# A change to a kernel

A Trainium2 kernel in Tile. Each change is traced through the code before it is run; then its result is given, and at the end why.

## The inputs

From the reference program:

~~~python
D_MODEL = 2048
BATCH = 1
SEQ = 256
DEPTH = 2
N_A_LAYERS = DEPTH // 2
N_B_LAYERS = DEPTH - N_A_LAYERS
MEM_LEN = 256
MEM_HEADS = 4
MEM_HEAD_DIM = 128
MEM_WIDTH = MEM_HEADS * MEM_HEAD_DIM
MIX_WIDTH = D_MODEL
POOL_WIDTH = MIX_WIDTH - MEM_WIDTH
POOL_WINDOWS = (2, 4, 8, 16)
N_POOL_GROUPS = len(POOL_WINDOWS)
POOL_GROUP = POOL_WIDTH // N_POOL_GROUPS
DIFF_HEAD_DIM = 64
DIFF_V_DIM = 2 * DIFF_HEAD_DIM
DIFF_HEADS = POOL_WIDTH // DIFF_V_DIM
DIFF_QK_WIDTH = DIFF_HEADS * DIFF_HEAD_DIM
DIFF_V_WIDTH = DIFF_HEADS * DIFF_V_DIM
KV_WIDTH = 2 * DIFF_QK_WIDTH + DIFF_V_WIDTH
ROPE_THETA = 500000.0
ROPE_DIM = DIFF_HEAD_DIM // 4
D_FF = 4 * D_MODEL
Q_BLOCK = 128
EPS = 1e-6
NEG_INF = -1e30
kernel_name = 'yoco_pool_diffattn_memory_hybrid'
_drawn_inputs = setup_inputs
def setup_inputs(seed: int = 0) -> dict:
    key = jax.random.key(seed)
    ks = jax.random.split(key, 20)
    f32 = jnp.float32
    def nrm(k, shape, scale):
        return jax.random.normal(k, shape, f32) * scale
    def gain(k, shape, noise=0.02):
        return 1.0 + noise * jax.random.normal(k, shape, f32)
    return {
        'x': nrm(ks[0], (BATCH, SEQ, D_MODEL), 1.0),
        'mem': nrm(ks[1], (BATCH, MEM_LEN, D_MODEL), 1.0),
        'mix_norm': gain(ks[2], (DEPTH, D_MODEL)),
        'w_in': nrm(ks[3], (DEPTH, D_MODEL, MIX_WIDTH), D_MODEL ** -0.5),
        'w_out': nrm(ks[4], (DEPTH, MIX_WIDTH, D_MODEL), 0.5 * MIX_WIDTH ** -0.5),
        'mem_norm': gain(ks[5], (DEPTH, D_MODEL)),
        'w_mem_kv': nrm(ks[6], (DEPTH, D_MODEL, 2 * MEM_WIDTH), D_MODEL ** -0.5),
        'mem_q_norm': gain(ks[7], (DEPTH, MEM_HEAD_DIM)),
        'mem_k_norm': gain(ks[8], (DEPTH, MEM_HEAD_DIM)),
        'ffn_norm': gain(ks[9], (DEPTH, D_MODEL)),
        'w_ff1': nrm(ks[10], (DEPTH, D_MODEL, D_FF), D_MODEL ** -0.5),
        'w_ff2': nrm(ks[11], (DEPTH, D_FF, D_MODEL), 0.5 * D_FF ** -0.5),
        'pool_w': nrm(ks[12], (N_A_LAYERS, N_POOL_GROUPS, POOL_GROUP, POOL_GROUP), POOL_GROUP ** -0.5),
        'pool_scale': gain(ks[13], (N_A_LAYERS, POOL_WIDTH), 0.1),
        'kv_norm': gain(ks[14], (D_MODEL,)),
        'w_kv': nrm(ks[15], (D_MODEL, KV_WIDTH), D_MODEL ** -0.5),
        'k_norm': gain(ks[16], (DIFF_HEAD_DIM,)),
        'q_norm': gain(ks[17], (N_B_LAYERS, DIFF_HEAD_DIM)),
        'diff_lambda': nrm(ks[18], (N_B_LAYERS, 4, DIFF_HEAD_DIM), 0.1),
        'subln_norm': gain(ks[19], (N_B_LAYERS, DIFF_V_DIM)),
    }
def setup_inputs(seed=0):
    import zlib
    import numpy as np
    out = dict(_drawn_inputs(seed))
    spreads = {}
    factors = {'mix_norm': 6.318,
     'mem_norm': 8.0,
     'mem_q_norm': 8.0,
     'mem_k_norm': 8.0,
     'ffn_norm': 3.539,
     'kv_norm': 8.0,
     'k_norm': 8.0,
     'q_norm': 8.0,
     'subln_norm': 8.0}
    for name, (base, spread) in spreads.items():
        noise = np.random.default_rng([zlib.crc32(name.encode()), seed]).standard_normal(out[name].shape)
        drawn = base * np.exp(spread * noise) if base else spread * noise
        out[name] = __import__('jax').numpy.asarray(drawn.astype(out[name].dtype))
    for name, factor in factors.items():
        out[name] = (out[name] * factor).astype(out[name].dtype)
    return out
~~~

## The kernel

This version passes the check below. Parts that the changes do not touch are left out, as marked.

~~~python
import math
from contextlib import ExitStack
import numpy as np
import concourse.bass as bass
import concourse.tile as tile
from concourse import mybir
from concourse._compat import with_exitstack
F32 = mybir.dt.float32
F32R = mybir.dt.float32r
BF16 = mybir.dt.bfloat16
AF = mybir.ActivationFunctionType
ALU = mybir.AluOpType
AX = mybir.AxisListType
PSUM = bass.MemoryType.PSUM
P = 128
T = 256
NK = 16
HEADS = 12
EPS = 1e-6
LAM_INIT = 0.8 - 0.6 * math.exp(-0.3)
NH = 725
NBLK = 5800
SLOTS, AHEAD, LOADS, KOFF, RAWS = 6, 3, 3, 2, 4
LAG = 4
CN = 0.5 ** (1.0 / 3.0)
LNC = math.log(CN)
G_MIX, G_MEM, G_FFN, G_KV = 0, 32, 64, 96
G_PS, G_MQ, G_MK, G_QN, G_KN, G_SUB = 112, 124, 126, 128, 129, 130
G_QR, G_KR = 131, 163
NPAR = 195
C_ID, C_MASK, C_COS, C_SIN, C_INV = 0, 128, 256, 288, 320
NCST = 336
NLAM = 256
WIN = (2, 4, 8, 16)
class Nothing:
    def _same(self, *a, **k):
        return self
    __call__ = __getattr__ = __getitem__ = __enter__ = _same
    __add__ = __radd__ = __sub__ = __rsub__ = __mul__ = __rmul__ = __floordiv__ = __neg__ = _same
    def __exit__(self, *a):
        return False
class Plan:
    def __init__(self):
        self.entries = []
        self.npos = 0
        self.jobs = []
        self.slabs = []
        self.whole = set()
# ... lines 49 to 70 left out
        rows = sorted(self.loads, key=lambda r: r[0] == "N" and 8 * r[1] + 8 > self.npos)
        self.row = {r: h for h, r in enumerate(rows)}
        of = {}
# ... lines 74 to 80 left out
class Feed:
    def __init__(self, nc, wst, wpool, rows, plan, dry):
        self.nc, self.wst, self.wpool, self.rows = nc, wst, wpool, rows
# ... lines 84 to 87 left out
        self.raw = {}
# ... lines 89 to 91 left out
        if not dry:
            self.hi = wpool.tile([P, SLOTS * 512], F32R, name="hi_ring")
            self.lo = wpool.tile([P, SLOTS * 512], F32R, name="lo_ring")
            self.busy = [False] * (SLOTS + 2)
            self.at = 0
    def load(self, upto):
        while self.lp < min(upto, len(self.plan.loads)):
# ... lines 99 to 101 left out
            if r[0] == "N":
                n = min(1024, (self.plan.npos - 8 * r[1]) * P)
                t = self.wpool.tile([P, 1024], F32, tag="raw", bufs=RAWS, name=f"raw{h}")
            else:
                t = self.rows.tile([P, 1024], F32, tag="rows", bufs=3, name=f"slab{h}")
# ... lines 107 to 123 left out
        self.at = a + n
# ... lines 125 to 169 left out
    def fill(self, job):
        i = self.plan.where[job]
        while self.pp < min(i + 1 + AHEAD, len(self.plan.prep)):
            if not self._prepare(self.plan.prep[self.pp]):
                assert self.pp > i
                break
            self.pp += 1
    def free(self, job):
        for i in self.split.pop(job)[2]:
            self.busy[i] = False
    def skip(self, what):
        if self.dry:
            self.plan.entries.append(what)
        self.pos += what[4]
# ... lines 184 to 201 left out
    def block(self, what):
        hi, lo = self.quad(what)
        s = slice(self.pos % 4 * P, self.pos % 4 * P + P)
        return hi[:, s], lo[:, s]
    def used(self, n=1):
        self.pos += n
        if self.dry:
            self.plan.npos = self.pos
        elif (self.pos - 1) // 8 in self.plan.whole:
            if self.pos % 8 == 0:
                self.free(("R", self.pos // 8 - 1))
        elif self.pos % 4 == 0:
            self.free(("N", self.pos // 4 - 1))
    def slab(self, rows):
        if self.dry:
            self.plan.slabs.append(rows)
        self.slab_no += 1
        return self.slab_no - 1
    def job(self, n, j):
        job = ("S", n, j)
        if self.dry:
            self.plan.jobs.append(job)
            return Nothing(), Nothing()
        self.fill(job)
        return self.split[job][:2]
    def job_used(self, n, j):
        if not self.dry:
            self.free(("S", n, j))
# ... lines 230 to 249 left out
def trunk(ctx: ExitStack, tc: tile.TileContext, *args):
    plan = Plan()
    none = Nothing()
    program(none, none, plan, True, *[none] * len(args))
    plan.close()
    program(ctx, tc, plan, False, *args)
    return plan.order
def program(ctx, tc, plan, dry, xT, memT, par, lam, cst, wst, yT):
    nc = tc.nc
    cp = ctx.enter_context(tc.tile_pool(name="cp", bufs=1))
    sp = ctx.enter_context(tc.tile_pool(name="sp", bufs=1))
    wp = ctx.enter_context(tc.tile_pool(name="wp", bufs=1))
    tp = ctx.enter_context(tc.tile_pool(name="tp", bufs=1))
    vp = ctx.enter_context(tc.tile_pool(name="vp", bufs=1))
    pp = ctx.enter_context(tc.tile_pool(name="pp", bufs=1, space=PSUM))
# ... lines 265 to 269 left out
    def at(d, fn, rank=0):
        pend.setdefault(now[0] + d, []).append((rank, fn))
    def tick():
        now[0] += 1
        for _, fn in sorted(pend.pop(now[0], []), key=lambda r: r[0]):
            fn()
    def flush():
        while pend:
            tick()
    def vt(name):
        return vp.tile([P, T], F32, tag="v", bufs=6, name=name)
    def bk(tag, name, shape=(P, 512)):
        return pp.tile(list(shape), F32, tag=tag, bufs=1, name=name)
    turnm = [0]
    def mmt(name):
        turnm[0] += 1
        return bk(f"m{(turnm[0] - 1) % 3}", name)
    def stt(out, a, s, b, op0, op1, **kw):
        nc.vector.scalar_tensor_tensor(out=out, in0=a, scalar=s, in1=b, op0=op0, op1=op1, **kw)
    param = cp.tile([P, NPAR], F32, name="param")
    const = cp.tile([P, NCST - P], F32, name="const")
    idr = cp.tile([P, P], F32R, name="idr")
    memraw = sp.tile([P, NK, T], F32, tag="S1", name="memraw")
    resid = sp.tile([P, NK, T], F32, name="resid")
    nc.scalar.dma_start(param, par)
    cp.tile([P, 8], F32, name="gap")
    def load_mem(k, n):
        nc.sync.dma_start(memraw[:, k : k + n, :], memT[:, k : k + n, :])
    def load_x(k, n):
        nc.sync.dma_start(resid[:, k : k + n, :], xT[:, k : k + n, :])
# ... lines 300 to 310 left out
    ones_d = cp.tile([P, P], F32, name="ones_d")
    ones_h = cp.tile([P, 2], F32, name="ones_h")
    eps = cp.tile([P, 1], F32, name="eps")
    lnc = cp.tile([P, 1], F32, name="lnc")
# ... lines 315 to 318 left out
    warm = pp.tile([P, P], F32, tag="st", bufs=1, name="warm")
    for _ in range(10):
        nc.tensor.matmul(warm, ones_d, ones_d, start=True, stop=True)
    def gcol(c):
        return param[:, c : c + 1]
    def rsqrt(out, mean):
        l = vt("rs_l")
        nc.scalar.activation(l, mean, AF.Ln, bias=eps)
        h = vt("rs_h")
        nc.scalar.activation(h, l, AF.Exp, bias=lnc, scale=-0.5)
        t = vt("rs_t")
        nc.scalar.activation(t, h, AF.Square)
        t2 = vt("rs_t2")
        stt(t2, mean, EPS, t, ALU.add, ALU.mult)
        stt(out, t2, 3.0 * CN * CN, h, ALU.subtract, ALU.mult, reverse0=True)
    def rough(lns, n):
        w = [cp.tile([P, 16], F32, tag="w8", bufs=8, name="rc")[:, :n] for _ in range(2)]
        for c, v, kw in lns:
            nc.scalar.activation(w[0][:, c], v, AF.Ln, **kw)
        nc.scalar.activation(w[1], w[0], AF.Exp, bias=lnc, scale=-0.5)
        return w[1]
    def rsqrt_cols(out, v, h=None):
        n = v.shape[-1]
        if h is None:
            h = rough([(slice(0, n), v, {})], n)
        w = [cp.tile([P, 16], F32, tag="w8", bufs=8, name="rc")[:, :n] for _ in range(2)]
        nc.vector.tensor_mul(w[0], h, h)
        nc.vector.tensor_mul(w[1], w[0], v)
        stt(out, w[1], 3.0 * CN * CN, h, ALU.subtract, ALU.mult, reverse0=True)
    def stat(name):
        return pp.tile([P, T], F32, tag="st", bufs=1, name=name)
    def split_gain(dst, src, g):
        nc.scalar.activation(dst[:, 0:T], src, AF.Copy, scale=g)
        stt(dst[:, T : 2 * T], src, g, dst[:, 0:T].bitcast(F32), ALU.mult, ALU.subtract)
    def split_plain(dst, src):
        nc.scalar.copy(dst[:, 0:T], src)
        nc.vector.tensor_sub(dst[:, T : 2 * T], src, dst[:, 0:T].bitcast(F32))
    def a_part(ps, w, l, n, ks, xs, first=True, last=True):
        ks = list(ks)
        i = 0
        while i < len(ks):
            two = []
            for k in ks[i : i + (1 if feed.pos % 2 else 2)]:
                two.append((i, k, *feed.block((w, l, k, n, 1))))
                feed.used()
                i += 1
            for j, k, hi, lo in two:
                nc.tensor.matmul(ps, hi, xs[:, k, :], start=first and j == 0, stop=False)
            for j, k, hi, lo in two:
                nc.tensor.matmul(
                    ps[:, T : 2 * T], lo, xs[:, k, 0:T], start=False,
                    stop=last and j == len(ks) - 1,
                )
            if feed.pos % 4 == 0:
                tick()
    def c_tile(ps, w, l, n, ks, xs):
        for i, k in enumerate(ks):
            hi, lo = feed.block((w, l, k, n, 1))
            nc.tensor.matmul(ps[:, 0:T], hi, xs[:, k, 0:T], start=i == 0, stop=False)
            nc.tensor.matmul(ps[:, 0:T], hi, xs[:, k, T : 2 * T], start=False, stop=False)
            nc.tensor.matmul(ps[:, 0:T], lo, xs[:, k, 0:T], start=False, stop=i == len(ks) - 1)
            feed.used()
            if feed.pos % 4 == 0:
                tick()
    def wide_step(ps, what, xs, k, i=None):
        i = k if i is None else i
        hi, lo = feed.quad(what)
        for t in range(2):
            xh = xs[:, k, t * P : t * P + P]
            xl = xs[:, k, T + t * P : T + t * P + P]
            nc.tensor.matmul(ps[t], xl, hi, start=i == 0, stop=False)
            nc.tensor.matmul(ps[t], xh, hi, start=False, stop=False)
            nc.tensor.matmul(ps[t], xh, lo, start=False, stop=i == NK - 1)
        feed.used(4)
        tick()
    def b_tile(ps, w, l, c, xs, ks=range(NK)):
        for i, k in enumerate(ks):
            wide_step(ps, (w, l, k, c, 4), xs, k, i)
    def rstd_from(name):
        st = stat("st_" + name)
        nc.tensor.matmul(st, ones_d, acc[name], start=True, stop=True)
        r = vp.tile([P, T], F32, tag="r_" + name, name="r_" + name)
        rsqrt(r, st)
        return r
    def columns(name):
        st = stat("tc_" + name)
        for i in range(2):
            nc.tensor.matmul(
                st[:, 2 * i : 2 * i + 2], acc[name][:, i * P : i * P + P], ones_d[:, 0:2],
                start=True, stop=True,
            )
        v = cp.tile([P, 2], F32, tag="m2", bufs=12, name="cv")
        nc.vector.tensor_scalar_add(v, st[:, 0:4].rearrange("p (a b) -> p a b", b=2)[:, :, 0], EPS)
        col = cp.tile([P, 2], F32, tag="c_" + name, name="c_" + name)
        rsqrt_cols(col, v)
        col2 = cp.tile([P, 2], F32, tag="d_" + name, name="d_" + name)
        nc.vector.tensor_mul(col2, col, col)
        return col, col2
    def key_rows(ps, cols, d):
        n = 512 // d
        raw = tp.tile([P, 2, 512], F32, tag="rows", bufs=3, name="krow")
        v = vp.tile([P, 2, n], F32, tag="w16", bufs=6, name="kv")
        for t in range(2):
            nc.scalar.activation(raw[:, t, :], ps[t], AF.Copy, scale=cols[0][:, t : t + 1])
            sq = tp.tile([P, 512], F32, tag="rowsq", bufs=1, name="ksq")
            nc.scalar.activation(sq, raw[:, t, :], AF.Square)
            nc.vector.tensor_reduce(
                out=v[:, t, :], in_=sq.rearrange("p (h d) -> p h d", d=d), axis=AX.X, op=ALU.add
            )
        v = v.rearrange("p t n -> p (t n)")
        nc.vector.tensor_scalar(out=v, in0=v, scalar1=1.0 / d, scalar2=EPS, op0=ALU.mult, op1=ALU.add)
        y = vp.tile([P, 2 * n], F32, tag="w16", bufs=6, name="ky")
        rsqrt_cols(y, v)
        for t in range(2):
            rows = raw[:, t, :].rearrange("p (h d) -> p h d", d=d)
            yb = y[:, t * n : t * n + n].unsqueeze(2).to_broadcast([P, n, d])
            nc.vector.tensor_mul(rows, rows, yb)
        return raw
    def query_rows(ps, cols, d):
        raw = tp.tile([P, 2, 512], F32, tag="rows", bufs=3, name="qrow")
        n = 512 // d
        v = vp.tile([P, 2 * n], F32, tag="w16", bufs=6, name="qv")
        for t in range(2):
            nc.scalar.copy(raw[:, t, :], ps[t])
            sq = tp.tile([P, 512], F32, tag="rowsq", bufs=1, name="qsq")
            nc.scalar.activation(sq, raw[:, t, :], AF.Square, scale=d ** -0.5)
            nc.vector.tensor_reduce(
                out=v[:, n * t : n * t + n], in_=sq.rearrange("p (h d) -> p h d", d=d),
                axis=AX.X, op=ALU.add,
            )
            nc.vector.tensor_scalar(
                out=v[:, n * t : n * t + n], in0=v[:, n * t : n * t + n],
                scalar1=cols[1][:, t : t + 1], scalar2=EPS, op0=ALU.mult, op1=ALU.add,
            )
        return raw, v
    def query_scale(v, cols):
        n = v.shape[-1] // 2
        y = vp.tile([P, 2 * n], F32, tag="y16", bufs=3, name="qy")
        rsqrt_cols(y, v)
        for t in range(2):
            nc.vector.tensor_scalar_mul(
                y[:, n * t : n * t + n], y[:, n * t : n * t + n], cols[0][:, t : t + 1]
            )
        return y
    def rope(raw, tabs):
        for t in range(2):
            rows = raw[:, t, :].rearrange("p (h d) -> p h d", d=64)
            c, s = (x[:, 16 * t : 16 * t + 16].unsqueeze(1) for x in tabs)
            a = cp.tile([P, 8, 16], F32, tag="rope_a", bufs=2, name="ra")
            b = vp.tile([P, 8, 16], F32, tag="rope_b", bufs=2, name="rb")
            nc.vector.tensor_mul(a, rows[:, :, 0:16], c.to_broadcast([P, 8, 16]))
            nc.vector.tensor_mul(
                b[:, :, 0:8], rows[:, :, 8:16], s[:, :, 0:8].to_broadcast([P, 8, 8])
            )
            nc.vector.tensor_mul(
                b[:, :, 8:16], rows[:, :, 0:8], s[:, :, 8:16].to_broadcast([P, 8, 8])
            )
            nc.vector.tensor_add(rows[:, :, 0:16], a, b)
    def rope_tables(g, name):
        tabs = []
        for i, c in enumerate((C_COS, C_SIN)):
            t = cp.tile([P, 32], F32, name=f"{name}{i}")
            gb = param[:, g + 16 * i : g + 16 * i + 16].unsqueeze(1).to_broadcast([P, 2, 16])
            nc.vector.tensor_mul(
                t.rearrange("p (a b) -> p a b", a=2),
                const[:, c - P : c - P + 32].rearrange("p (a b) -> p a b", a=2), gb,
            )
            tabs.append(t)
        return tabs
    def turn_rows(raw, i, dst, g):
        t4 = bk("o" if i else "t", "tr", (P, 2, T))
        for c in range(2):
            for t in range(2):
                nc.tensor.transpose(
                    t4[:, c, t * P : t * P + P], raw[:, t, (i + c) * P : (i + c) * P + P], ident
                )
        nc.scalar.activation(dst, t4, AF.Copy, scale=g)
    held = {}
    def mem_query(src, gq, cols):
        q = vt("mq")
        sq = vt("mq_sq")
        nc.scalar.activation(sq, src, AF.Square)
        nc.scalar.activation(q, src, AF.Copy, scale=gq)
        y = cp.tile([P, 2], F32, tag="m2", bufs=12, name="mq_y")
        def stats():
            st = held["t"][:, 384:388]
            for t in range(2):
                nc.tensor.matmul(
                    st[:, 2 * t : 2 * t + 2], sq[:, t * P : t * P + P], ones_h,
                    start=True, stop=True,
                )
            v2 = cp.tile([P, 2], F32, tag="m2", bufs=12, name="mq_v")
            nc.vector.tensor_mul(v2, st.rearrange("p (a b) -> p a b", b=2)[:, :, 0], cols[1])
            nc.vector.tensor_scalar_add(v2, v2, EPS)
            def scale():
                rsqrt_cols(y, v2)
                nc.vector.tensor_mul(y, y, cols[0])
            at(1, scale)
        at(2, stats, 2)
        return q, y
    def mem_head(q, y, k, v, e, pT, out, lag, tag):
        def scores():
            s = bk(tag, "ms", (P, 2, T))
            for t in range(2):
                nc.tensor.matmul(s[:, t, :], q[:, t * P : t * P + P], k, start=True, stop=True)
            m = cp.tile([P, 2], F32, tag="m2", bufs=12, name="mm_max")
            nc.vector.tensor_reduce(out=m, in_=s, axis=AX.X, op=ALU.max, negate=True)
            nc.vector.tensor_mul(m, m, y)
            z = cp.tile([P, 2], F32, tag="m2", bufs=12, name="mm_sum")
            for t in range(2):
                nc.scalar.activation(
                    e[:, t, :], s[:, t, :], AF.Exp, bias=m[:, t : t + 1], scale=y[:, t : t + 1],
                    accum_out=z[:, t : t + 1],
                )
            def norm():
                zr = cp.tile([P, 2], F32, tag="m2", bufs=12, name="mm_rec")
                nc.vector.reciprocal(zr, z)
                for t in range(2):
                    nc.vector.tensor_scalar_mul(e[:, t, :], e[:, t, :], zr[:, t : t + 1])
            at(2, norm)
        def turn():
            t4 = bk("t", "mt", (P, 2, T))
            for mb in range(2):
                for t in range(2):
                    nc.tensor.transpose(
                        t4[:, mb, t * P : t * P + P], e[:, t, mb * P : mb * P + P], ident
                    )
            nc.scalar.copy(pT, t4)
        def pv():
            o = bk("o", "mo", (P, T))
            for mb in range(2):
                nc.tensor.matmul(o, v(mb), pT[:, mb, :], start=mb == 0, stop=mb == 1)
            nc.scalar.copy(out[:, 0:T], o)
            nc.vector.tensor_sub(out[:, T : 2 * T], o, out[:, 0:T].bitcast(F32))
        at(lag, scores, 3)
        at(lag + 4, turn, 2)
        at(lag + 8, pv, 1)
    def mem_gain(l):
        g = cp.tile([P, 1], F32, tag=f"mqg{l}", name=f"mqg{l}")
        nc.vector.tensor_scalar_mul(g, gcol(G_MQ + l), 128.0 ** -0.5)
        return g
    def add_square(key, src, first, act=False):
        if first:
            acc[key] = vp.tile([P, T], F32, tag="acc", bufs=1, name="acc")
            nc.gpsimd.tensor_mul(acc[key], src, src)
            return
        sq = vt("psq")
        if act:
            nc.scalar.activation(sq, src, AF.Square)
        else:
            nc.gpsimd.tensor_mul(sq, src, src)
        nc.gpsimd.tensor_add(acc[key], acc[key], sq)
    def later_square(n):
        if n == 0:
            acc["x"] = vp.tile([P, T], F32, tag="acc", bufs=1, name="acc")
            nc.scalar.activation(acc["x"], resid[:, 0, :], AF.Square)
            return
        sq = vt("later")
        nc.scalar.activation(sq, resid[:, n, :], AF.Square)
        nc.vector.tensor_add(acc["x"], acc["x"], sq)
    def resid_add(ps, n):
        nc.vector.tensor_add(resid[:, n, :], resid[:, n, :], ps[:, 0:T])
        nc.vector.tensor_add(resid[:, n, :], resid[:, n, :], ps[:, T : 2 * T])
    def resid_done(n, splits, square=True):
        for dst, g in splits:
            split_gain(dst[:, n, :], resid[:, n, :], gcol(g + n))
        if square:
            add_square("x", resid[:, n, :], n == 0)
    def ffn(l, xs, tags, done):
        ZS, SS = 22, 5
        za = sp.tile([P, NK, 512], F32R, tag=tags[0], name=f"za{l}")
        zb = sp.tile([P, NK, 512], F32R, tag=tags[1], name=f"zb{l}")
        room = sp.tile([P, 4096], F32, tag="big", name=f"room{l}")
        feed.extra = None if dry else sp.tile([P, 2048], F32R, tag="half", name=f"slot{l}")
        feed.rows_whole = True
        pairs = [room[:, 1024 * j : 1024 * j + 1024] for j in range(3)]
        douts = [room[:, 3072 + 512 * j : 3584 + 512 * j] for j in range(2)]
        r = []
        banks = []
        made = [-1]
        whole = [0]
        ran = [0]
        downs = [0]
        def zs(j, n=1):
            s = j % ZS
            t, s = (za, s) if s < NK else (zb, s - NK)
            return t[:, s : s + n, :]
        def z(j):
            return zs(j)[:, 0, :]
        def sit(i):
            s = ZS - NK + 2 * (i % SS)
            return zb[:, s : s + 2, :].rearrange("p a c -> p (a c)")
        def both(i):
            return pairs[i % 3].rearrange("p (a c) -> p a c", a=2)
        def convert(i, late):
            y = both(i)
            u, v = y[:, :, 0:T], y[:, :, T : 2 * T]
            part = pairs[i % 3].rearrange("p (a c) -> p a c", c=P)
            a11, a21, s3, s4, a12, a22, _, s2 = (part[:, c, :] for c in range(8))
            sums = pairs[i % 3].rearrange("p (a c) -> p a c", a=2)[:, :, T : 2 * T]
            def add():
                nc.vector.tensor_add(u, u, v)
            def relu():
                stt(u, u, 0.0, r[0].unsqueeze(1).to_broadcast([P, 2, T]), ALU.max, ALU.mult)
            def square():
                nc.scalar.activation(u, u, AF.Square)
            def high():
                assert dry or (2 * i < ZS or downs[0] >= 8 * ((2 * i + 1 - ZS) // NK + 1)), i
                nc.scalar.copy(zs(2 * i, 2)[:, :, 0:T], u)
            def low():
                whole[0] = 2 * i + 2
                zz = zs(2 * i, 2)
                nc.vector.tensor_sub(zz[:, :, T : 2 * T], u, zz[:, :, 0:T].bitcast(F32))
            def combine():
                nc.vector.tensor_sub(s3, a21, a11)
                nc.vector.tensor_add(
                    part[:, 6:8, :], a22.unsqueeze(1).to_broadcast([P, 2, P]), part[:, 1:3, :]
                )
                nc.vector.tensor_sub(s4, a12, s2)
            def sums_high():
                assert dry or ran[0] > i - SS, i
                nc.scalar.copy(sit(i)[:, 0:512].rearrange("p (a c) -> p a c", a=2), sums)
            def sums_low():
                h, l = (sit(i)[:, c : c + 512].rearrange("p (a c) -> p a c", a=2) for c in (0, 512))
                nc.vector.tensor_sub(l, sums, h.bitcast(F32))
                made[0] = i
            steps = (add, relu, square, high, low, combine, sums_high, sums_low)
            for d, fn in zip(late, steps):
                at(d, fn)
        def narrow(ps, w, n, ks, src):
            for j in range(0, NK, 2):
                two = []
                for k in ks[j : j + 2]:
                    two.append((k, *feed.block((w, l, k, n, 1))))
                    feed.used()
                assert dry or w == "w_ff1" or whole[0] > ks[j + 1]
                for k, hi, lo in two:
                    nc.tensor.matmul(ps, hi, src(k), start=k == ks[0], stop=False)
                for k, hi, lo in two:
                    nc.tensor.matmul(
                        ps[:, T : 2 * T], lo, src(k)[:, 0:T], start=False, stop=k == ks[-1]
                    )
                if j % 4 == 2:
                    tick()
        def up_tile(j, ps):
            narrow(ps, "w_ff1", j, list(range(NK)), lambda k: xs[:, k, :])
            if not r:
                r.append(rstd_from("x"))
            nc.scalar.copy(pairs[j // 2 % 3][:, 512 * (j % 2) : 512 * (j % 2) + 512], ps)
            if j % 2:
                convert(j // 2, (1, 1, 2, 2, 3, 4, 5, 6) if j == 63 else (1, 2, 3, 4, 6, 7, 8, 10))
        def down_tile(q, n, ps):
            ks = list(range(q * NK, q * NK + NK))
            if l == 1 and q == 3 and n == 7:
                for k in ks:
                    hi, lo = feed.block(("w_ff2", l, k, n, 1))
                    zk = z(k)
                    nc.tensor.matmul(ps[:, 0:T], hi, zk[:, 0:T], start=k == ks[0], stop=False)
                    nc.tensor.matmul(ps[:, 0:T], hi, zk[:, T : 2 * T], start=False, stop=False)
                    nc.tensor.matmul(ps[:, 0:T], lo, zk[:, 0:T], start=False, stop=k == ks[-1])
                    feed.used()
                    if feed.pos % 4 == 0:
                        tick()
                nc.vector.tensor_add(resid[:, n, :], resid[:, n, :], ps[:, 0:T])
                done(n)
                return
            narrow(ps, "w_ff2", n, ks, z)
            dout = douts[downs[0] % 2]
            downs[0] += 1
            nc.scalar.copy(dout, ps)
            def add():
                nc.vector.tensor_add(resid[:, n, :], resid[:, n, :], dout[:, 0:T])
                nc.vector.tensor_add(resid[:, n, :], resid[:, n, :], dout[:, T : 2 * T])
                if q == 3:
                    done(n)
            at(1, add)
        def bank():
            return pp.tile([P, 512], F32, tag="st", bufs=1, name="x_bank")
# ... lines 697 to 700 left out
            def plain(c, t):
                zk = z(2 * i + c)
                return zk[:, t * P : t * P + P], zk[:, T + t * P : T + t * P + P]
            def summed(c):
                return sit(i)[:, c * P : c * P + P], sit(i)[:, 512 + c * P : 512 + c * P + P]
# ... lines 706 to 711 left out
            def run(j):
                assert dry or made[0] >= i, i
                hi, lo = feed.job(n, j)
                for c, (p, a) in enumerate(sides[j]):
                    s = slice(512 * c, 512 * c + 512)
                    (ah, al), ps = a(), banks[p]
                    nc.tensor.matmul(ps, al, hi[:, s], start=i == 0, stop=False)
                    nc.tensor.matmul(ps, ah, hi[:, s], start=False, stop=False)
                    nc.tensor.matmul(ps, ah, lo[:, s], start=False, stop=i == 31)
                feed.job_used(n, j)
                if j == 3:
                    ran[0] = i + 1
            return run
        def open_banks():
            ms = [f"m{(turnm[0] + i) % 3}" for i in range(3)]
            for p, tag in enumerate((*ms, "n0", "n1", "o", "t")):
                banks.append(bk(tag, f"p{p}"))
        def finish_banks():
            p1, p2, p5, p6, p3, p7, p4 = banks
            low = tp.tile([P, 2, 512], F32, tag="rows", bufs=3, name="c_a")
            upp = tp.tile([P, 2, 512], F32, tag="rows", bufs=3, name="c_b")
# ... lines 733 to 744 left out
            def turn(h):
                c = 8 + 2 * h
                t4 = pp.tile([P, 2, T], F32, tag="t", bufs=1, name="ct")
                for e in range(2):
                    n = (2 * h + e) // 4
                    w = (2 * h + e) % 4 * P
                    for t, side in enumerate((upp, low)):
                        nc.tensor.transpose(t4[:, e, t * P : t * P + P], side[:, n, w : w + P], ident)
                nc.vector.tensor_add(resid[:, c : c + 2, :], resid[:, c : c + 2, :], t4)
                done(c)
                done(c + 1)
            for h in range(4):
                at(8 + h, lambda h=h: turn(h))
        tiles = [("f", j) for j in range(NK)]
        for q in range(3):
# ... lines 760 to 790 left out
        def last():
            go(range(ups, len(tiles)))
            feed.rows_whole = False
        return last
    big = sp.tile([P, 4096], F32, tag="big", name="big0")
    half = sp.tile([P, 2048], F32, tag="half", name="half0")
# ... lines 797 to 808 left out
    mems = sp.tile([P, NK, 512], F32R, tag="S0", name="mems0")
    xs = sp.tile([P, NK, 512], F32R, tag="S2", name="xs0")
    def mem_chunk(k):
        split_gain(mems[:, k, :], memraw[:, k, :], gcol(G_MEM + k))
    def x_chunk(k):
        split_gain(xs[:, k, :], resid[:, k, :], gcol(G_MIX + k))
    def two_squares(key, src, k):
        two = src[:, k : k + 2, :].rearrange("p a t -> p (a t)")
        if k == 0:
            acc[key] = tp.tile([P, 2 * T], F32, tag="acc2", bufs=1, name="acc2")
            nc.scalar.activation(acc[key], two, AF.Square)
            return
        sq = tp.tile([P, 512], F32, tag="rowsq", bufs=1, name="sq2")
        nc.scalar.activation(sq, two, AF.Square)
        nc.vector.tensor_add(acc[key], acc[key], sq)
        if k == NK - 2:
            both, acc[key] = acc[key], vp.tile([P, T], F32, tag="acc", bufs=1, name="acc")
            nc.vector.tensor_add(acc[key], both[:, 0:T], both[:, T : 2 * T])
# ... lines 827 to 851 left out
        at(8, lambda i=i: turn_rows(mrow, 2 * i, mk[:, 2 * i : 2 * i + 2, :], gcol(G_MK)))
    mv = tp.tile([P, 2, 512], F32, tag="rows", bufs=3, name="mv0")
    for t in range(2):
        nc.scalar.activation(mv[:, t, :], vps[t], AF.Copy, scale=mem_c[0][:, t : t + 1])
    cat = sp.tile([P, NK, 512], F32R, tag="S0", name="cat0")
# ... lines 857 to 859 left out
    ld = cp.tile([P, 2], F32, tag="m2", bufs=12, name="ld")
# ... lines 861 to 864 left out
    le = cp.tile([P, 2], F32, tag="m2", bufs=12, name="le")
    nc.scalar.activation(le, ld, AF.Exp)
    nlam = cp.tile([P, 1], F32, name="nlam")
# ... lines 868 to 883 left out
    mq0 = tp.tile([P, 4, T], F32, tag="rows", bufs=3, name="mq0")
    for i in range(2):
        at(4, lambda i=i: turn_rows(rows0, 2 * i, mq0[:, 2 * i : 2 * i + 2, :], mqg0))
# ... lines 887 to 892 left out
    pooled = sp.tile([P, 12, 512], F32R, tag="S1", name="pooled")
# ... lines 894 to 914 left out
        def mean():
            stt(res, cur[:, :, 16:], 1.0 / w, up[:, :, 16:], ALU.mult, ALU.subtract)
            inv = const[:, C_INV - P : C_INV - P + w].unsqueeze(1).to_broadcast([P, 3, w])
            nc.vector.tensor_mul(res[:, :, 0:w], cur[:, :, 16 : 16 + w], inv)
            nc.vector.tensor_sub(res[:, :, 0:w], res[:, :, 0:w], up[:, :, 16 : 16 + w])
# ... lines 920 to 957 left out
    def last_group():
        group_w(0)
        flush()
    fx = sp.tile([P, NK, 512], F32R, tag="S2", name="fx0")
# ... lines 962 to 966 left out
    x_kv = sp.tile([P, NK, 512], F32R, tag="S2", name="x_kv")
# ... lines 968 to 971 left out
    x_mx = sp.tile([P, NK, 512], F32R, tag="S0", name="x_mx")
    for n in range(NK):
        at(14 + 2 * n, lambda n=n: split_gain(x_mx[:, n, :], resid[:, n, :], gcol(G_MIX + 16 + n)))
    kv = sp.tile([P, 4096], F32, tag="big", name="big1")
    k8 = sp.tile([P, 2048], F32, tag="half", name="half1")
    vv = kv[:, 0:3072].rearrange("p (a d) -> p a d", a=2)
    def kT(c, n=1):
        t, c = (k8, c) if c < 8 else (kv[:, 3072:4096], c - 8)
        return t[:, c * T : c * T + n * T].rearrange("p (c t) -> p c t", t=T)
    mems1 = sp.tile([P, NK, 512], F32R, tag="S1", name="mems1")
    def mem_again(p):
        t = wp.tile([P, 4, T], F32, tag="raw", bufs=4, name="memraw1")
        nc.sync.dma_start(t, memT[:, 4 * p : 4 * p + 4, :])
        for k in range(4):
            at(
                6 + 2 * k,
                lambda k=k: split_gain(mems1[:, 4 * p + k, :], t[:, k, :], gcol(G_MEM + 16 + 4 * p + k)),
            )
    for p in range(4):
        at(46 + 9 * p, lambda p=p: mem_again(p))
    ktab = rope_tables(G_KR, "krope")
    qtab = rope_tables(G_QR, "qrope")
    qcol = cp.tile([P, 1], F32, name="qcol")
    nc.vector.tensor_scalar_mul(qcol, gcol(G_QN), 0.125)
    def pair_of_banks(c, name):
        if c % 2:
            return [bk(f"n{i}", name) for i in range(2)]
        return [mmt(name) for _ in range(2)]
    late = list(range(8, NK)) + list(range(8))
    c1 = []
    at(12, lambda: c1.extend(columns("x")))
    for c in range(3):
        ps = pair_of_banks(c, "k1")
        b_tile(ps, "w_kv", 0, c, x_kv, late if c == 0 else range(NK))
        rows = key_rows(ps, c1, 64)
        rope(rows, ktab)
        for i in range(2):
            at(
                10,
                lambda i=i, c=c, rows=rows: turn_rows(
                    rows, 2 * i, kT(4 * c + 2 * i, 2), gcol(G_KN)
                ),
            )
    for c in range(3):
        ps = pair_of_banks(c + 1, "v1")
        b_tile(ps, "w_kv", 0, 3 + c, x_kv)
        for t in range(2):
            nc.scalar.activation(
                vv[:, t, 512 * c : 512 * c + 512], ps[t], AF.Copy, scale=c1[0][:, t : t + 1]
            )
    att = sp.tile([P, 8192], F32, tag="S2", name="att")
    mk1 = att[:, 0:1024].rearrange("p (h t) -> p h t", h=4)
    mqg1 = mem_gain(1)
    ps = pair_of_banks(0, "mk1")
    b_tile(ps, "w_mem_kv", 1, 0, mems1)
    mrow1 = key_rows(ps, mem_c, P)
    for i in range(2):
        at(8, lambda i=i: turn_rows(mrow1, 2 * i, mk1[:, 2 * i : 2 * i + 2, :], gcol(G_MK + 1)))
    ps = pair_of_banks(1, "mv1")
    b_tile(ps, "w_mem_kv", 1, 1, mems1)
    mv1 = tp.tile([P, 2, 512], F32, tag="rows", bufs=3, name="mv1")
    for t in range(2):
        nc.scalar.activation(mv1[:, t, :], ps[t], AF.Copy, scale=mem_c[0][:, t : t + 1])
    off = [1024]
    def carve(n):
        off[0] += n
        return att[:, off[0] - n : off[0]]
    e1b = [carve(512).rearrange("p (m t) -> p m t", m=2) for _ in range(2)]
    e0b = [carve(256).rearrange("p (m t) -> p m t", m=2) for _ in range(2)]
    ab = [carve(384) for _ in range(2)]
    aTb = [carve(384) for _ in range(2)]
    pT1 = carve(512).rearrange("p (a t) -> p a t", a=2)
    qb = [[carve(512).rearrange("p (m t) -> p m t", m=2) for _ in range(2)] for _ in range(3)]
    em1 = carve(512).rearrange("p (a t) -> p a t", a=2)
    for pair in qb:
        nc.vector.memset(pair[0][64:128], 0.0)
        nc.vector.memset(pair[1][0:64], 0.0)
    def turn_queries(rows, i, pair):
        t4 = bk("t", "tq", (P, 2, T))
        for c in range(2):
            for t in range(2):
                nc.tensor.transpose(
                    t4[:, c, t * P : t * P + P], rows[:, t, (i + c) * P : (i + c) * P + P], ident
                )
        for g, r in enumerate((slice(0, 64), slice(64, 128))):
            nc.scalar.activation(pair[g][r], t4[r], AF.Copy, scale=qcol[r])
    gsub = cp.tile([P, 1], F32, name="gsub")
    nc.vector.tensor_scalar_mul(gsub, gcol(G_SUB), 1.0 - LAM_INIT)
    idb = cp.tile([P, P], BF16, name="idb")
    nc.vector.tensor_copy(idb, ident)
    mkb = cp.tile([P, P], BF16, name="mkb")
    mask = vt("mask")[:, 0:P]
    nc.sync.dma_start(mask, cst[:, C_MASK : C_MASK + P])
    nc.vector.tensor_copy(mkb, mask)
    cat1 = sp.tile([P, NK, 512], F32R, tag="S1", name="cat1")
    def diff_head(h, q, y, lag):
        j = h // 2
        e1, e0, a, aT = e1b[h % 2], e0b[h % 2], ab[h % 2], aTb[h % 2]
        yh = y.rearrange("p (t j m h) -> p t j m h", t=2, j=2, m=2)[:, :, j % 2, :, h % 2]
        ar = cat1[:, 14 + h % 2, 0:384]
        ez = vp.tile([P, 2], F32, tag="m4", bufs=6, name="ez")
        def scores():
            s1 = bk("n0", "s1", (P, 2, T))
            s0 = bk("n1", "s0", (P, 2, P))
            for m in range(2):
                kk = kT(6 * m + j)[:, 0, :]
                nc.tensor.matmul(s1[:, m, :], q[:, m, P:T], kk, start=True, stop=False)
                nc.tensor.matmul(s1[:, m, P:T], idb, mkb, start=False, stop=True)
            for m in range(2):
                kk = kT(6 * m + j)[:, 0, 0:P]
                nc.tensor.matmul(s0[:, m, :], q[:, m, 0:P], kk, start=True, stop=False)
                nc.tensor.matmul(s0[:, m, :], idb, mkb, start=False, stop=True)
            mx = vp.tile([P, 4], F32, tag="m4", bufs=6, name="mx")
            z = vp.tile([P, 4], F32, tag="m4", bufs=6, name="z")
            for t, s in ((1, s1), (0, s0)):
                mi = mx[:, 2 * t : 2 * t + 2]
                nc.vector.tensor_reduce(out=mi, in_=s, axis=AX.X, op=ALU.max, negate=True)
                nc.vector.tensor_mul(mi, mi, yh[:, t, :])
            for t, s, e in ((1, s1, e1), (0, s0, e0)):
                for m in range(2):
                    c = 2 * t + m
                    nc.scalar.activation(
                        e[:, m, :], s[:, m, :], AF.Exp, bias=mx[:, c : c + 1],
                        scale=yh[:, t, m : m + 1], accum_out=z[:, c : c + 1],
                    )
            def norm():
                z0, z1 = (z.rearrange("p (t m) -> p t m", m=2)[:, :, m] for m in range(2))
                zr = cp.tile([P, 2], F32, tag="m2", bufs=12, name="zr")
                nc.vector.reciprocal(zr, z1)
                zl = cp.tile([P, 2], F32, tag="m2", bufs=12, name="zl")
                stt(zl, z0, nlam, zr, ALU.mult, ALU.mult)
                for t, e, dst in ((1, e1, a[:, P : P + T]), (0, e0, a[:, 0:P])):
                    stt(dst, e[:, 1, :], zl[:, t : t + 1], e[:, 0, :], ALU.mult, ALU.add)
                nc.sync.dma_start(ar.bitcast(F32), a)
                stt(ez, z0, EPS, z0, ALU.mult, ALU.mult)
            at(2, norm)
        def turn():
            held["t"] = bk("t", "dt")
            t3 = held["t"][:, 0:384]
            for i in range(3):
                s = slice(i * P, i * P + P)
                nc.tensor.transpose(t3[:, s].bitcast(F32R), ar[:, s], idr)
            nc.scalar.copy(aT, t3)
        osb = []
        def pv():
            o = bk("o", "do", (P, 2, P))
            hs = slice(h * P, h * P + P)
            nc.tensor.matmul(o[:, 0, :], aT[:, 0:P], vv[:, 0, hs], start=True, stop=True)
            nc.tensor.matmul(o[:, 1, :], aT[:, P:T], vv[:, 0, hs], start=True, stop=False)
            nc.tensor.matmul(o[:, 1, :], aT[:, T : T + P], vv[:, 1, hs], start=False, stop=True)
            ss = cp.tile([P, 2], F32, tag="m2", bufs=12, name="o_ss")
            junk = vt("o_sq")
            for t in range(2):
                nc.scalar.activation(
                    junk[:, t * P : t * P + P], o[:, t, :], AF.Square, accum_out=ss[:, t : t + 1]
                )
            h2 = rough(
                [(slice(t, t + 1), ss[:, t : t + 1], dict(scale=1.0 / P, bias=ez[:, t : t + 1])) for t in range(2)],
                2,
            )
            def norm():
                v = cp.tile([P, 2], F32, tag="m2", bufs=12, name="o_v")
                stt(v, ss, 1.0 / P, ez, ALU.mult, ALU.add)
                yo = cp.tile([P, 2], F32, tag="m2", bufs=12, name="o_y")
                rsqrt_cols(yo, v, h2)
                x = vt("osb").rearrange("p (a b) -> p a b", a=2)
                for t in range(2):
                    nc.vector.tensor_scalar_mul(x[:, t, :], o[:, t, :], yo[:, t : t + 1])
                osb.append(x)
            at(3, norm)
        def back():
            f = bk("st", "o_t", (P, T))
            for t in range(2):
                nc.tensor.transpose(f[:, t * P : t * P + P], osb[0][:, t, :], ident)
            split_gain(cat1[:, h, :], f, gsub)
        at(lag, scores, 0)
        at(lag + 4, turn, 1)
        at(lag + 8, pv, 3)
        at(lag + 12, back, 4)
    for c in range(3):
        ps = pair_of_banks(0, "q1")
        b_tile(ps, "w_in_q", 1, c, x_mx)
        rows, v = query_rows(ps, c1, 64)
        rope(rows, qtab)
        y = query_scale(v, c1)
        for i in range(2):
            j = 2 * c + i
            q = qb[j % 3]
            at(4 + 4 * i, lambda i=i, q=q, rows=rows: turn_queries(rows, 2 * i, q))
            for g in range(2):
                diff_head(2 * j + g, q[g], y, 6 + 4 * (2 * i + g))
    ma, mb, mc = (f"m{(turnm[0] + i) % 3}" for i in range(3))
    for h in range(4):
        ps = bk((ma, mb, mc, mb)[h], "mq1")
        c_tile(ps, "w_in", 1, 12 + h, range(NK), x_mx)
        q, y = mem_query(ps[:, 0:T], mqg1, c1)
        mem_head(
            q, y, mk1[:, h, :], lambda c, h=h: mv1[:, c, h * P : h * P + P],
            em1, pT1, cat1[:, 12 + h, :], 4, ma,
        )
    fx1 = sp.tile([P, NK, 512], F32R, tag="S0", name="fx1")
    spots = (mc, mb, "n0", "n1", ma)
    low = list(range(8))
    parts = [(0, low), (1, low), (0, [12, 8]), (1, [12, 8]), (2, low + [12, 8]), (3, low + [12, 8])]
    parts += [(n, [13, 9, 14]) for n in range(4)] + [(4, low + [12, 8, 13, 9, 14])]
    parts += [(n, [10, 15, 11]) for n in range(5)]
    opened = {}
    left = {n: NK for n in range(5)}
    for n, part in parts + [(n, range(NK)) for n in range(5, NK)]:
        first = n not in opened
        if first:
            opened[n] = bk(spots[n % 5], "wo")
        left[n] = left.get(n, NK) - len(part)
        a_part(opened[n], "w_out", 1, n, part, cat1, first=first, last=left[n] == 0)
        if left[n] == 0:
            resid_add(opened[n], n)
            if n < 5:
                at(2 + n, lambda n=n: resid_done(n, [(fx1, G_FFN + 16)]))
            else:
                resid_done(n, [(fx1, G_FFN + 16)])
    flush()
    down = ffn(1, fx1, ("S2", "S1"), lambda n: nc.sync.dma_start(yT[:, n, :], resid[:, n, :]))
    down()
    flush()
    assert feed.pos + 16 * feed.slab_no == NBLK, feed.pos
def _constants():
    c = np.zeros((P, NCST), np.float32)
    c[:, C_ID : C_ID + P] = np.eye(P)
    c[:, C_MASK : C_MASK + P] = np.where(np.arange(P)[None, :] > np.arange(P)[:, None], -1e30, 0.0)
    pos = np.arange(T, dtype=np.float32)
    inv = np.float32(500000.0) ** (-(np.arange(8, dtype=np.float32) * np.float32(2.0)) / np.float32(16.0))
    ang = (pos[:, None] * inv[None, :].astype(np.float32)).astype(np.float32)
    cos, sin = np.cos(ang), np.sin(ang)
    for t in range(2):
        r = slice(t * P, t * P + P)
        c[:, C_COS + 16 * t : C_COS + 16 * t + 16] = np.concatenate([cos[r], cos[r]], 1)
        c[:, C_SIN + 16 * t : C_SIN + 16 * t + 16] = np.concatenate([-sin[r], sin[r]], 1)
    c[:, C_INV : C_INV + 16] = (1.0 / np.arange(1, 17)).astype(np.float32)
    return c
def _params(a):
    p = np.zeros((P, NPAR), np.float32)
    for l in range(2):
        p[:, G_MIX + 16 * l : G_MIX + 16 * l + 16] = a["mix_norm"][l].reshape(16, P).T
        p[:, G_MEM + 16 * l : G_MEM + 16 * l + 16] = a["mem_norm"][l].reshape(16, P).T
        p[:, G_FFN + 16 * l : G_FFN + 16 * l + 16] = a["ffn_norm"][l].reshape(16, P).T
        p[:, G_MQ + l] = a["mem_q_norm"][l]
        p[:, G_MK + l] = a["mem_k_norm"][l]
    p[:, G_KV : G_KV + 16] = a["kv_norm"].reshape(16, P).T
    p[:, G_PS : G_PS + 12] = a["pool_scale"][0].reshape(12, P).T
    for c, rows, g in ((G_QN, G_QR, a["q_norm"][0]), (G_KN, G_KR, a["k_norm"])):
        for b in (0, 64):
            p[b : b + 16, c] = 1.0
            p[b + 16 : b + 64, c] = g[16:]
        p[:, rows : rows + 32] = np.concatenate([g[0:16], g[8:16], g[0:8]])[None]
    p[:, G_SUB] = a["subln_norm"][0]
    return p
def kernel(**inputs):
    import concourse.bacc as _bacc
    from concourse.bass_utils import run_bass_kernel_spmd as _run
    a = {k: np.asarray(v) for k, v in inputs.items()}
    def chunks(v):
        return np.ascontiguousarray(v.reshape(T, NK, P).transpose(2, 1, 0))
    arrays = {
        "in_x": chunks(a["x"][0]),
        "in_mem": chunks(a["mem"][0]),
        "in_par": _params(a),
        "in_lam": np.ascontiguousarray(np.broadcast_to(a["diff_lambda"][0].reshape(1, NLAM), (P, NLAM))),
        "in_cst": _constants(),
    }
    nc = _bacc.Bacc("TRN2", target_bir_lowering=False, num_devices=1)
    args = [
        nc.dram_tensor(n, v.shape, mybir.dt.from_np(v.dtype), kind="ExternalInput").ap()
        for n, v in arrays.items()
    ]
    args.append(nc.dram_tensor("in_w", (NH, P, 1024), F32, kind="ExternalInput").ap())
    args.append(nc.dram_tensor("out_y", (P, NK, T), F32, kind="ExternalOutput").ap())
    with tile.TileContext(nc) as tc:
        order = trunk(tc, *args)
    w = np.zeros((NH, P, 1024), np.float32)
    mats = {n: a[n] for n in ("w_in", "w_out", "w_mem_kv", "w_ff1", "w_ff2")}
    mats["pool_w"] = a["pool_w"][0]
    mats["w_kv"] = a["w_kv"][None]
    q = a["w_in"][:, :, :1536].reshape(2, 2048, 2, 3, 2, P)
    mats["w_in_q"] = q.transpose(0, 1, 3, 4, 2, 5).reshape(2, 2048, 1536)
    pos = 0
    for name, l, k, n, width in order:
        h, b = divmod(pos, 8)
        s = width * P
        m = mats[name][l, k * P : k * P + P]
        w[h, :, b * P : b * P + s] = m[:, n * s : n * s + s]
        pos += width
    arrays["in_w"] = w
    r = _run(nc, [arrays], core_ids=[0])
    y = r.results[0]["out_y"]
    return np.ascontiguousarray(y.transpose(2, 1, 0)).reshape(1, T, NK * P)
~~~

## The check

Each version is built for the chip and then run in the instruction-level simulator with its race detector on. The run must end, and the outputs must be finite and agree with the reference within bounds. A version can fail by a data race, a semaphore race, a deadlock, NaN or inf, wrong values, a read of memory that it has not written, or a refusal by the build. The simulator fills memory that was never written with NaN and refuses most reads of bytes that still belong to an earlier tile. Tile gives a tile its slot at its first write; tiles of one tag take their slots in the order in which the code first writes them, while other ready work may be reordered; a deadlock over slots is found when the kernel is built.

## Change 1, to the kernel above

~~~diff
--- before.py
+++ after.py
@@ -514,7 +514,7 @@
                 rsqrt_cols(y, v2)
                 nc.vector.tensor_mul(y, y, cols[0])
             at(1, scale)
-        at(2, stats, 2)
+        at(2, stats, 7)
         return q, y
     def mem_head(q, y, k, v, e, pT, out, lag, tag):
         def scores():
@@ -1145,7 +1145,7 @@
                 nc.tensor.transpose(f[:, t * P : t * P + P], osb[0][:, t, :], ident)
             split_gain(cat1[:, h, :], f, gsub)
         at(lag, scores, 0)
-        at(lag + 4, turn, 1)
+        at(lag + 4, turn, 6)
         at(lag + 8, pv, 3)
         at(lag + 12, back, 4)
     for c in range(3):
~~~

### Trace

1. Hunk 1, in `mem_query`: the rank of `stats` in `at(2, stats, ...)` goes from 2 to 7. It touches the PSUM bank of tag `t` through `held["t"][:, 384:388]`, the `v` tile `sq`, and the `m2` tile `v2`.
Hunk 2, in `diff_head`: the rank of `turn` at `lag + 4` goes from 1 to 6. It touches `held["t"]`, the bank of tag `t`, `ar` (rows 14 and 15 of `cat1`) and `aT`.

2. What a rank does: `tick` runs `sorted(pend.pop(now[0], []), key=lambda r: r[0])`. A rank therefore orders only callbacks of one tick; no delay moves. The other printed ranks are diff `scores` 0, mem `pv` 1, mem `turn` 2, both mem `scores` and diff `pv` 3, and `back` 4. Within a tick the diff `turn` now follows `pv` and `back`, and `stats` follows `turn`.

3. Tick numbers: let B be the tick after the last `b_tile` of `w_in_q` (16 ticks per tile). Heads of c=2 have lags 6, 10, 14, 18, so diff `turn` falls at B+10, 14, 18, 22; the c=1 heads put theirs at B-6, B-2, B+2, B+6. Each `c_tile` advances 16 positions, thus 4 ticks. The four `mem_query` calls happen at B+4, 8, 12, 16, and `stats` falls at B+6, 10, 14, 18. Each one shares a tick with a diff `turn`.

4. Does `stats` still find the bank of the right turn? In the first trip, at B+6, `turn` (6) executes `held["t"] = bk("t", "dt")` and then `stats` (7) writes columns 384 to 387. The same holds at B+10, B+14 and B+18. The old order was 1 then 2, so the relative order is kept. Had only hunk 2 been made, `stats` would have used the previous tick's tile.

5. Can another `t` tile come between them? `turn_queries` takes tag `t` at B+4 and B+8; mem `turn` takes it at B+12, 16, 20, 24. None shares a tick with 6, 10, 14, 18. Thus `mt` at B+12 follows the last access to the B+10 tile, and `held["t"]` is never a tile whose successor has already been coded.

6. PSUM inside that bank: the transposes fill columns 0 to 383, `nc.scalar.copy(aT, t3)` reads them, and `stats` writes 384 to 387 with `start=True, stop=True`. The PSUM page of the Trainium skill says a first matmul clears bits and not data, and neither side accumulates later. The engine conflict between the scalar copy and TensorE lies in one tile, whose accesses Tile serializes by bank. This order is the old one.

7. Does `pv` before `turn` disturb `aT`? At one tick `pv` of head h-1 reads `aTb[(h-1) % 2]` and `turn` of head h writes `aTb[h % 2]`: different buffers. The next write to the first is `turn` of h+1, four ticks on. `ar` of head h is loaded at lag+2, read at lag+4, and reloaded by head h+2 at lag+10. Last: head 11 reads row 15 at B+22, while mem `pv` writes rows 14 and 15 at B+24 and B+28. `back` writes `cat1[:, h, :]`, h at most 11, so it never meets `ar`.

8. Slot rotation of `v` (6 slots): `junk` in `pv` now comes before `stats` reads `sq`. First writes run o_sq(B-2), osb(B+1), o_sq(B+2), q0, sq0(B+4), osb(B+5), o_sq(B+6). The last does not take the slot of `sq0`; `sq0` is replaced by o_sq at B+10, after `stats` at B+6. In the middle trip o_sq at B+14 replaces `sq1`, read at B+10.

9. Slot rotation of `m2` (12 slots): `ss` now precedes `v2`. After `ss` at B+10 come v2, y (B+11), zr, zl, m, z (B+12), then v at B+13 while `ss` is still read. That is seven, below 12. `v2` is read at the next tick. `w8` (8 slots) gets no allocation from `stats` or `turn`; `h2` sees four from `scale` and two from `norm`, which fits.

10. Could the other banks form a cycle? `pv` uses `o`, `back` uses `st`, diff `scores` use `n0` and `n1`; neither moved callback takes these. `turn` depends on the DMA of its own head, issued two ticks earlier, and `pv` on the previous head's turn, so neither waits for something coded after it through the swap.

11. Left-out lines: group_u, group_w and others may register callbacks, but the printed layer 0 memory queries go through `turn_rows(rows0, ...)` into `mq0`, and the only printed `mem_query` call is in layer 1.

12. Weighing: the riskiest access is the write of `held["t"][:, 384:388]`, closed by `turn` at 6 preceding `stats` at 7 in each shared tick. Buffers, tags and values stay as they were, and only issue order within ticks shifts. The forecast is that the version passes.

Verdict before the run: it passes the check (chance of passing: 95 in 100).

### Result

The version passed the check.

## Why change 1 passed

A near version deadlocked:

~~~text
DeadlockException: Deadlock detected!
Tile mt_11127 (needed by I-11128, InstMatmult from kernel.py::543) is waiting for a slot of tag 't' of pool 'pp' (bufs=1); all of that tag's slots are held by dt_11074.
Tile slab485_12568 (needed by I-12569, InstDMACopy from kernel.py::110) is waiting for a slot of tag 'rows' of pool 'tp' (bufs=3); all of that tag's slots are held by mv1_9732, slab477_12407, slab478_12427.
Tile do_11218 (needed by I-11219, InstMatmult from kernel.py::1119) is waiting for a slot of tag 'o' of pool 'pp' (bufs=1); all of that tag's slots are held by do_11056.
[cut]
~~~

From that version to this one:

~~~diff
--- before.py
+++ after.py
@@ -515,5 +515,5 @@
                 nc.vector.tensor_mul(y, y, cols[0])
             at(1, scale)
-        at(2, stats, 2)
+        at(2, stats, 7)
         return q, y
     def mem_head(q, y, k, v, e, pT, out, lag, tag):
~~~

The place that could break is the bank of tag `t`, with `bufs=1`. `stats` does not allocate it; it takes whatever `held["t"]` names, and only the diff `turn` sets that. Both run in the same ticks, and `tick` sorts by rank, so `at(2, stats, 7)` against `at(lag + 4, turn, 6)` makes `stats` write the tile that `turn` has just made. Its accesses are then coded before the next `mt`.

In the near version `stats` had rank 2 and `turn` 6. `stats` at B+14 then wrote the `dt` made at B+10, while the mem `turn` at B+12 had already asked for `mt`. The message shows this: `mt_11127` waits for tag `t`, held by `dt_11074`.

The message does not name what stopped `stats` from being moved ahead. A likely closing of the cycle: `v2` shares tag `m2` with `z` of the mem `scores` at B+12 and is first written after it; that Exp also writes `em1`, which the `mt` transposes must read first. The waits for `slab485_12568` and `do_11218` are likely consequences. The deciding rules come from the code's rank sort and from tag order at first write.

On a chip. No chip run of this version is shown, and a pass in the simulator leaves that open.

The trace in hindsight. The forecast was right. Step 4 decided it, with steps 3 and 5: turn before stats, and `mt` outside the shared ticks.

Step 4 is false in "the previous tick's tile": the previous diff `turn` lies four ticks earlier.

Step 8 is false in "`sq0` is replaced by o_sq at B+10" and "o_sq at B+14 replaces sq1". `mem_query` writes `sq` before `q`, and counting six first writes does not settle which tile takes a slot from the free pool; o_sq at B+10 and o_sq at B+14 both still follow `stats` at B+6 and B+10.

Step 9's seven and its six `w8` tiles recount correctly. Step 11 rests on left-out lines. The result settles the slot doubts of steps 8 to 10 for the checker.

To carry over. When ranks of same-tick callbacks change and one writes a one-slot tile through a shared handle, check that the setter still precedes the user, and that no other tile of that tag is coded between setting the handle and its last use.
